# A change to a kernel

A Trainium2 kernel in raw Bass. Each change is traced through the code before it is run; then its result is given, and at the end why.

## The inputs

From the reference program:

~~~python
D_MODEL = 1024
BATCH = 1
SEQ = 256
DEPTH = 1
D_MIX = D_MODEL
N_MIXERS = 4
GROUP_W = D_MIX // N_MIXERS
HEAD_DIM = 64
N_HEADS_GROUP = GROUP_W // HEAD_DIM
QK_SCALE = HEAD_DIM ** -0.5
POOL_WINDOWS = (2, 4, 8, 16)
POOL_CH = GROUP_W // len(POOL_WINDOWS)
MAX_WINDOW = 16
RWKV_DECAY_LORA = 64
RWKV_A_LORA = 64
RWKV_GATE_LORA = 128
RWKV_COLS = 3 * GROUP_W + RWKV_DECAY_LORA + RWKV_A_LORA + RWKV_GATE_LORA
RWKV_GN_EPS = 64e-5
GLA_GATE_LORA = 16
GLA_GATE_TAU = 16.0
GLA_COLS = 4 * GROUP_W + GLA_GATE_LORA
CHUNK = 64
D_IN = GROUP_W + 4 * GROUP_W + RWKV_COLS + GLA_COLS
D_FF = 2816
NORM_EPS = 1e-6
GATE_FLOOR = 1e-30
DEPTH_2 = 2
GRID_W = 64
NA_HEADS = 16
NA_HEAD_DIM = D_MODEL // NA_HEADS
NA_WIN_H = 8
NA_WIN_W = 16
MLA_HEADS = 16
MLA_Q_LORA = D_MODEL // 4
MLA_KV_LORA = D_MODEL // 8
MLA_NOPE = 64
MLA_ROPE = 32
MLA_V = 64
ROPE_THETA = 10000.0
Q_BLOCK = 128
FFN_DIM = 2816
N_EXPERTS = 8
TOP_K = 2
EXPERT_DIM = 1792
_drawn_inputs = setup_inputs
def setup_inputs(seed=0):
    out = dict(first_inputs(seed))
    for name, value in second_inputs(seed + 1).items():
        if name != "x":
            out[name + "_2"] = value
    return out
def setup_inputs(seed=0):
    import zlib
    import numpy as np
    out = dict(_drawn_inputs(seed))
    spreads = {}
    factors = {'pool_b': 6.183,
     'rwkv_k_k': 3.78,
     'rwkv_ln_b': 8.0,
     'na_rpb_2': 4.934,
     'mla_q_norm_2': 8.0,
     'mla_kv_norm_2': 8.0,
     'final_norm_2': 5.563}
    for name, (base, spread) in spreads.items():
        noise = np.random.default_rng([zlib.crc32(name.encode()), seed]).standard_normal(out[name].shape)
        drawn = base * np.exp(spread * noise) if base else spread * noise
        out[name] = __import__('jax').numpy.asarray(drawn.astype(out[name].dtype))
    for name, factor in factors.items():
        out[name] = (out[name] * factor).astype(out[name].dtype)
    return out
~~~

## The kernel

This version passes the check below. Parts that the changes do not touch are left out, as marked.

~~~python
from itertools import zip_longest
from contextlib import ExitStack
import numpy as np
import concourse.bass as bass
from concourse import mybir
F32 = mybir.dt.float32
F32R = mybir.dt.float32r
BF16 = mybir.dt.bfloat16
U32 = mybir.dt.uint32
ALU = mybir.AluOpType
ACT = mybir.ActivationFunctionType
AX_X = mybir.AxisListType.X
# ... lines 13 to 22 left out
SLOTS = P
# ... lines 24 to 101 left out
class Lane:
# ... lines 103 to 106 left out
    def wait(self, *marks):
        for m in marks:
            if m is None:
                continue
            sem, value = m
            if value > 0 and self.seen.get(sem.name, 0) < value:
                self.seen[sem.name] = value
                self.queue.append(lambda e, s=sem, v=value: e.wait_ge(s, v))
    def step(self, make, *after):
        self.wait(*after)
        self.n += 1
        self.queue.append(lambda e: make(e).then_inc(self.sem, 1))
        return self.mark()
# ... lines 120 to 129 left out
def build_program(nc, a, out):
    (_, MAIN), (_, ATT) = shape_constants()
    stack = ExitStack()
    with stack:
# ... lines 134 to 170 left out
        def dma(lane, dst, src, name, *after):
            s = sem("in_" + name)
            lane.wait(*after)
# ... lines 174 to 178 left out
        def meet():
            release()
            for l in (pe, act, dve, pool):
                l.wait(*scratch_free[0])
# ... lines 183 to 199 left out
        act.wait(*m_eps)
        for l in (pe, dve, pool):
            l.wait(got_main)
# ... lines 203 to 209 left out
        def low(e, s, n):
# ... lines 211 to 218 left out
        def fetch_now(src):
# ... lines 220 to 225 left out
            dve.plain(lambda e: low(e, s, nth))
# ... lines 227 to 263 left out
        s_turned, s_xn, s_high, s_low = (sem("xn_" + n) for n in ("turned", "scaled", "high", "low"))
# ... lines 265 to 424 left out
        def ffn(w, n, ada_first, ada_n, parts, following, ada_after=None, weight=None, rolled=False, prelude=None, halved=None,
# ... lines 426 to 555 left out
            def dve_unit(e, j):
                v_mult(e, j - 1)
                v_hlo(e, j - 1)
                low(e, B_, b0[B_] + j)
                low(e, A_, b0[A_] + j + 1)
                if has_ada(j):
                    v_ada(e, j, range(4))
                low(e, C_, b0[C_] + j)
# ... lines 564 to 619 left out
            def dve_ffn(e):
                low(e, C_, b0[C_])
                low(e, A_, b0[A_] + 1)
# ... lines 623 to 628 left out
                low(e, B_, b0[B_] + n - 1)
                if has_ada(n - 1):
                    v_ada(e, n - 1, range(4))
                low(e, A_, b0[A_] + n)
# ... lines 633 to 636 left out
                if following:
                    for s, nth, _ in nexts:
                        low(e, s, nth)
# ... lines 640 to 657 left out
        def linear(chunks, evac, parts, following):
# ... lines 659 to 680 left out
            for c, (src, form) in enumerate(chunks):
                s, nth = fetch(src)
                slots.append(s)
                pe.wait((s_lo[s], nth + 2), marks[c - 3] if c >= 3 else None)
# ... lines 685 to 728 left out
        def fork(flag, m_flag, fits, general):
            lanes = (sp, act, dve, pe, pool)
            for l in lanes:
                l.wait(m_flag)
# ... lines 733 to 781 left out
        chunks = {n: [a[n][c] for c in range(a[n].shape[0])]
                  for n in ("w_in", "w_out", "na_qk", "na_v", "na_o", "mla_o")}
        env |= {"first": first, "chunks": chunks}
        w0 = first["ffn1"][0]
        s_half = [sem("first_half_" + n) for n in ("landed", "high", "low")]
        HALF = CHUNK // 2
        turn[0], uses[0] = 1, 1
        def open_load(e):
            e.dma_start(raw[0][:, 0:HALF], w0[:, 0:HALF]).then_inc(s_half[0], 16)
            e.dma_start(raw[0][:, HALF:], w0[:, HALF:]).then_inc(s_raw[0], 16)
        def open_high(e, i):
            if i == 0:
                e.wait_ge(s_half[0], 16)
                e.activation(whi[0][:, 0:HALF], raw[0][:, 0:HALF], ACT.Copy).then_inc(s_half[1], 1)
            else:
                e.wait_ge(s_raw[0], 16)
                e.activation(whi[0][:, HALF:], raw[0][:, HALF:], ACT.Copy).then_inc(s_hi[0], 1)
        def open_low(e, i):
            if i == 0:
                e.wait_ge(s_half[1], 1)
                e.tensor_tensor(wlo[0][:, 0:HALF], raw[0][:, 0:HALF], whi[0][:, 0:HALF],
                                ALU.subtract).then_inc(s_half[2], 1)
            else:
                e.wait_ge(s_hi[0], 2)
                e.tensor_tensor(wlo[0][:, HALF:], raw[0][:, HALF:], whi[0][:, HALF:],
                                ALU.subtract).then_inc(s_lo[0], 1)
        sp.plain(open_load)
        split_ahead.append((0, 0, w0))
        m = norm([got_x[b] for b, _ in HALVES], None, lambda k: V("norm_ffn1", k), None, False,
                 act_at=[lambda e: (open_high(e, 0), e.wait_ge(*got_vec)), lambda e: open_high(e, 1)],
                 dve_at=[lambda e: (open_low(e, 0), e.wait_ge(*got_vec)), lambda e: open_low(e, 1)])
        ahead(first["ffn1"][1])
        m_cact = act.step(lambda e: e.activation(cact[:, :], vec[:, VEC["c_2"]:VEC["c_2"] + KT], ACT.Silu))
        dve.wait(m_cact)
        got_cst = dma(pool, cst[:, 2 * P:], a["cst"][:, 2 * P:], "cst", m[-1])
        acc = ffn(a["ffn1"], FFN_UNITS, 0, FFN_UNITS, m, chunks["w_in"][:2], halved=s_half[2])
        m = norm(acc, "half", lambda k: V("norm_mix", k), None, True)
        for l in (pe, act, dve, pool):
            l.wait(got_cst)
        acc = token_mixer(env, m)
        m = norm(acc, "plain", lambda k: V("norm_ffn2", k), None, False)
        flat_xn = xn[:, :, :].rearrange("p k t -> p (k t)")
        nf = a["rows"][0:1, :]
        m_nf = dma(pool, flat_xn[:, 0:D], bass.AP(tensor=nf.tensor, offset=nf.offset, ap=[[0, P], [1, D]]),
                   "norm_final", m[-1])
        early = {}
        acc = ffn(a["ffn2"], FFN_UNITS, FFN_UNITS, FFN_UNITS, m, chunks["na_qk"][:2], ada_after=m[-1],
                  also=lambda e, j: early["bias"](e, j))
        def take_mod(layer, pieces):
            b = VEC["b_ada_2"] + layer * MODS
            mt = dve.step(lambda e: e.tensor_tensor(mod[:, layer, :], MODP[:, layer * MODS:(layer + 1) * MODS],
                                                    vec[:, b:b + MODS], ALU.add), (s_adr, pieces))
            for i in (1, 4):
                sl = mod[:, layer, i * KT:(i + 1) * KT]
                mt = dve.step(lambda e, sl=sl: e.tensor_scalar_add(sl, sl, 1.0), mt)
            act.wait(mt)
            dve.wait(mt)
        def M(layer, i):
            return lambda k: mod[:, layer, i * KT + k:i * KT + k + 1]
        take_mod(0, 2 * FFN_UNITS)
        mx = advance(acc, "half", scale_row=flat_xn[:, 0:D], m_scale=m_nf)
        m = norm(mx, None, M(0, 1), M(0, 0), True)
        acc, m_row = neighbourhood(env, early, m)
        m = norm(acc, "row", M(0, 4), M(0, 3), True, row=spare[:, 0:D], m_row=m_row)
        s_kept = sem("second_gate_kept")
        def keep_row(e, m=m):
            e.wait_ge(*m[-1])
            e.activation(flat_xn[:, 0:D], spare[:, D:2 * D], ACT.Copy).then_inc(s_kept, 1)
        acc = ffn(a["ffn3"], FFN_UNITS, 2 * FFN_UNITS, ADA_UNITS - 2 * FFN_UNITS, m, chunks["mla_o"][:2],
                  ada_after=(s_kept, 1), prelude=keep_row)
        take_mod(1, ADA_UNITS)
        m = norm(acc, "row", M(1, 1), M(1, 0), True, row=flat_xn[:, 0:D], m_row=(s_kept, 1))
        acc, m_row, m_row2 = latent(env, m)
        m = norm(acc, "row", M(1, 4), M(1, 3), "alone", row=spare[:, 0:D], m_row=m_row)
        (A_, na, _), (B_, nb, _) = split_ahead
        C_, w_moe = turn[0], a["moe"]
        for s, n, src in ((C_, uses[C_], w_moe[0, 2]), (A_, na + 1, w_moe[1, 0]), (B_, nb + 1, w_moe[1, 1])):
            sp.plain(lambda e, s=s, n=n, src=src: load(e, s, n, src))
        with ExitStack() as ctx:
            row = spare[:, 2 * D:3 * D]
# ... lines 862 to 868 stand in the diff
                    l.wait(mc)
                acc = ffn(a["moe"], EXPERTS * EXPERT_UNITS, 0, 0, parts, [], rolled=True, weight=lambda j: (
                    comb[:, bass.ds(j // EXPERT_UNITS, 1), :] if not isinstance(j, int) else
                    comb[:, j // EXPERT_UNITS:j // EXPERT_UNITS + 1, :]).broadcast_to([P, 2, T]))
                final = sb("final_row", [P, D], ctx=ctx)
                fr = a["rows"][1:2, :]
                m_final = dma(pool, final[:, :], bass.AP(tensor=fr.tensor, offset=fr.offset, ap=[[0, P], [1, D]]),
                              "final_norm", *scratch_free[0])
                finish(acc, "row", row, m_row2, final[:, :], m_final)
            def sparse():
                acc, final, m_final = dispatched(env, ctx, R, row, m_row2)
                finish(acc, None, None, None, final, m_final)
            fork(R["flag"], R["m_flag"], sparse, dense)
        with nc.Block() as block:
            for lane, attach in ((sp, block.sync), (act, block.scalar), (dve, block.vector),
                                 (pe, block.tensor), (pool, block.gpsimd)):
                def run(e, lane=lane):
                    for item in lane.queue:
                        item(e)
                attach(run)
def token_mixer(env, m_in):
    a, sb, bank, pe, act, dve, pool = (env[n] for n in ("a", "sb", "bank", "pe", "act", "dve", "pool"))
    C, V, ident, ones, dma, meet = (env[n] for n in ("C", "V", "ident", "ones", "dma", "meet"))
    linear, square_sum, inv_root, rstd, y = (env[n] for n in ("linear", "square_sum", "inv_root", "rstd", "xn"))
    with ExitStack() as outer:
        p = sb("p", [P, MIX_TILES, T], ctx=outer)
        tok = sb("tok", [P, NB, T], ctx=outer)
        lora = sb("lora", [P, 2, G], ctx=outer)
        g2 = sb("g2", [P, G], ctx=outer)
        gw2 = sb("gw2", [GLA_LORA, G], ctx=outer)
        wga = sb("wga", [P, KT, GLA_LORA], ctx=outer)
        ga = sb("ga", [GLA_LORA, T], ctx=outer)
        wp = sb("wp", [P, GT, P], ctx=outer)
        m_z = pool.step(lambda e: e.memset(lora[:, :, :], 0.0))
        m_zp = pool.step(lambda e: e.memset(wp[:, :, :], 0.0))
        w_lora = [dma(pool, lora[0:64, 0, :], a["rwkv_w2"], "rwkv_w2", m_z),
                  dma(pool, lora[64:128, 1, :], a["rwkv_a2"], "rwkv_a2", m_z),
                  dma(pool, g2[:, :], a["rwkv_g2"], "rwkv_g2"),
                  dma(pool, gw2[:, :], a["gla_w2"], "gla_w2"),
                  dma(pool, wga[:, :, :], a["w_in_ga"], "w_in_ga")]
        w_pool = [dma(pool, wp[i % 2 * 64:i % 2 * 64 + 64, i // 2, i % 2 * 64:i % 2 * 64 + 64],
                      a["pool_w"][i], f"pool_w{i}", m_zp) for i in range(4)]
        unit = outer.enter_context(env["nc"].sbuf_tensor("sb_unit", [P, T], F32))
        m_unit = pool.step(lambda e: e.memset(unit[:, :], 1.0))
        gate = sb("gate", [P, GT, T], ctx=outer)
        lbs = sb("lbs", [P, 6], ctx=outer)
        tmp = sb("tmp", [P, GT, T], ctx=outer)
        gat = ExitStack()
        spare = env["ada_raw"][:, :, :].rearrange("p k n -> p (k n)")
        two = lambda z: z.rearrange("p (k t) -> p k t", k=GT)
        own = {"cumg": sb("cumg", [P, GT, T], ctx=gat)[:, :, :],
               "ex": [sb(f"ex{i}", [P, GT * T], ctx=gat)[:, :] for i in range(2)],
               "qpad": [sb(f"qpad{i}", [P, 2, GT, T], ctx=gat)[:, :, :, :] for i in range(2)],
               "sc": sb("sc", [P, MH, 3, P], ctx=gat)[:, :, :, :], "tok": tok[:, :, :]}
        lent = {"cumg": y[:, 0:2, :], "ex": [y[:, i:i + 2, :].rearrange("p k t -> p (k t)") for i in (2, 4)],
                "sc": spare[:, 0:MH * 3 * P].rearrange("p (h b t) -> p h b t", h=MH, b=3), "tok": y[:, 6:8, :]}
        gate2, tmp2, rstd2 = (two(spare[:, MH * 3 * P + i * GT * T:MH * 3 * P + (i + 1) * GT * T]) for i in range(3))
        for z in (own["sc"], lent["sc"], *own["qpad"]):
            m_zero = pool.step(lambda e, z=z: e.memset(z, 0.0), m_in[-1])
        rstd3 = two(spare[:, 0:GT * T])
        def evac(c, b, m):
            dst = p[:, 2 * c:2 * c + 2, :]
            src = b[:, :].rearrange("p (k t) -> p k t", k=2)
            if c % 2:
                return act.step(lambda e: e.activation(dst, src, ACT.Copy), m)
            return dve.step(lambda e: e.tensor_copy(dst, src), m)
        em = linear([(w, "channels") for w in env["chunks"]["w_in"]], evac, m_in, env["chunks"]["w_out"][:2])
        for k in range(KT):
            mga = pe.step(lambda e, k=k: e.matmul(bank[3][0:GLA_LORA, 0:T], wga[:, k, :], y[:, k, :],
                                                  start=k == 0, stop=k == KT - 1), w_lora[4], m_in[-1])
        mga = act.step(lambda e: e.activation(ga[:, :], bank[3][0:GLA_LORA, 0:T], ACT.Copy), mga)
        meet()
        ready = list(em) + [mga]
        for l in (pe, act, dve, pool):
            l.wait(*ready, *w_lora, *w_pool, m_unit, m_zero)
        lent_q, lent_w = (env["raw"][s][:, :] for s, _, _ in env["split_ahead"])
        half = 2 * GT * T
        lent["qpad"] = [lent_q[:, i * half:(i + 1) * half].rearrange("p (h k t) -> p h k t", h=2, k=GT)
                        for i in range(2)]
        for z in lent["qpad"]:
            m_zero = pool.step(lambda e, z=z: e.memset(z, 0.0))
        pool.wait(m_zero)
# ... lines 951 to 974 left out
        def gated_attention(bufs, banks, q, k, g, vt, dst, *after):
# ... lines 976 to 1006 left out
            def pairs(n):
                w, qz = levels[n], qpad[n % 2]
                lhs, *wait = ready[n]
                for ti in range(GT):
                    bk = bank[b_sc[ti]]
                    for blk in range(NB if w < P else 1):
                        tb = blk if w < P else 1
                        m = MM(bk[:, blk * T:(blk + 1) * T], lhs[:, ti * T + blk * P:ti * T + (blk + 1) * P],
                               qz[:, :, ti, tb * P:(tb + 1) * P], True, True, *wait, copied.get(n - 1))
# ... lines 1016 to 1049 left out
        def ln_floor(dst, src, tmp, *after):
            big = float(2 ** 64)
            m1 = TS(dve, tmp, src, float(2.0 ** -50), big, ALU.is_lt, ALU.mult, *after)
            m2 = STT(src, tmp, 1.0, src, ALU.max, ALU.mult, m1)
            m3 = AC(dst, src, ACT.Ln, m2)
            return STT(dst, tmp, float(-64 * np.log(2.0) / big), dst, ALU.mult, ALU.add, m3)
# ... lines 1056 to 1118 left out
        with ExitStack() as c3:
# ... lines 1120 to 1160 left out
            md = TS(dve, gate[:, :, :], cum[:, :, :], -float(np.exp(-0.5)), None, ALU.mult, None, m6)
# ... lines 1162 to 1180 left out
            dve.wait(lent["end"])
# ... lines 1182 to 1229 left out
            def tile_stages(ti):
# ... lines 1231 to 1296 left out
                for c in (0, 2, 1):
                    if c == 1:
                        pe.wait(m2)
# ... lines 1300 to 1347 left out
        env["sp"].wait(m_gat, m_win)
# ... lines 1349 to 1354 left out
    step, n = ap.ap[-1]
# ... lines 1356 to 1381 left out
        m1 = dve.step(lambda e: e.tensor_scalar(mx[:, i, 0:2], mx[:, i, 0:2], -scale, None, ALU.mult), m1)
# ... lines 1383 to 1462 left out
        m1 = linear([(w, "channels") for w in ch["na_qk"]] + [(w, "tokens") for w in ch["na_v"]],
                    lambda c, b, m: evac_qk(c, b, m) if c < 8 else evac_v(c - 8, b, m), m_in, ch["na_o"][:2])
# ... lines 1465 to 1476 left out
def latent(env, m_in):
# ... lines 1478 to 1481 left out
    with ExitStack() as ctx:
# ... lines 1483 to 1509 left out
        for l in (pe, dve, act, pool):
            l.wait(*got)
# ... lines 1512 to 1526 left out
        m1 = dve.step(lambda e: e.tensor_tensor(kr[rp, :], bank[2][rp, 0:T], A("cos", None, HD, QH), ALU.mult), m)
        m2 = dve.step(lambda e: e.tensor_tensor(k[rp, 0, :], bank[2][rp, T:2 * T], A("sin", None, HD, QH), ALU.mult), m)
        m1 = dve.step(lambda e: e.tensor_tensor(kr[rp, :], kr[rp, :], k[rp, 0, :], ALU.add), m1, m2)
# ... lines 1530 to 1543 left out
        for l in (pe, act, dve):
            l.wait(m_v, m_krot, m_ckv, m_cq)
        pe.wait(*m_pad)
# ... lines 1547 to 1577 left out
        m = attend(env, ctx, "mla", lambda i, qb: (q[:, i, qb * P:(qb + 1) * P], k[:, i, :]),
                   lambda i, kb: v[:, kb, i * HD:(i + 1) * HD], float(QH) ** -0.5, None, [m_kr, m_v], follow)
# ... lines 1580 to 1582 left out
def router(env, ctx, m_row, parts):
# ... lines 1584 to 1594 left out
    full = sb("most_taken", [P, 2], ctx=ctx)
    scr = sb("router_scratch", [P, 1], ctx=ctx)
    flag = sb("flag", [1, 1], mybir.dt.int32, ctx=ctx)
    pick = sb("pick", [P, NB, 4, SLOTS], F32R, ctx=ctx)
# ... lines 1599 to 1604 left out
    (r_logit, r_turned, r_taken, r_pos, r_total, r_exp, r_high, r_plain, r_low, r_scr, r_less, r_rank, r_pick, r_flag,
     r_ghi, r_glo) = (sem("router_" + n) for n in (
        "logits", "turned", "taken", "positions", "totals", "exp", "high", "plain", "low", "tables", "less", "ranks",
        "picks", "flag", "gathered_high", "gathered_low"))
    got = dma(pool, wr[:, :, :], a["router"], "router", *marks)
    def pe_route(e):
# ... lines 1611 to 1615 left out
                             start=n == 0 and b == 0, stop=n == KT - 1, skip_group_check=True)
        l.then_inc(r_logit, 1)
        for i, (b, q) in enumerate(TURNS):
            for kk in range(4):
                l = e.transpose(bank[i][:, kk * P:(kk + 1) * P], xn[:, 4 * q + kk, b * P:(b + 1) * P], ident)
            l.then_inc(r_turned, 1)
        before = C("triangle")
        e.wait_ge(r_taken, 1)
        e.wait_ge(r_less, 1)
        e.matmul(POS[:, 0:E], before, tk[:, 0, :], start=True, stop=True)
        e.matmul(POS[:, E:2 * E], ones, tk[:, 0, :], start=True, stop=False)
        e.matmul(POS[:, E:2 * E], before, tk[:, 1, :], start=False, stop=True).then_inc(r_pos, 1)
        e.wait_ge(r_plain, 2)
        e.matmul(TOTAL, ones, tk[:, 0, :], start=True, stop=False)
        e.matmul(TOTAL, ones, tk[:, 1, :], start=False, stop=True).then_inc(r_total, 1)
        e.wait_ge(r_pick, 4)
        e.wait_ge(r_plain, 4)
        e.wait_ge(r_high, 4)
        for part, count in enumerate((r_ghi, r_glo)):
            for r in range(4):
                if part == 1 and r % 2 == 0:
                    e.wait_ge(r_low, r + 2)
                if part == 0 and r == 3:
                    e.wait_ge(r_flag, 1)
                for kk in range(2):
                    k = 2 * r + kk
                    for b in range(NB):
                        l = e.matmul(GATHER[r][part][:, kk * 2 * SLOTS:(kk + 1) * 2 * SLOTS],
                                     xt[part][:, b, k * P:(k + 1) * P],
                                     pick[:, b, 0:2, :].rearrange("p e t -> p (e t)"),
                                     start=b == 0, stop=b == NB - 1)
                l.then_inc(count, 1)
    def act_route(e):
        e.activation(scr[:, :], env["epss"][:, 0:1], ACT.Exp).then_inc(r_scr, 1)
        e.wait_ge(r_less, 1)
        e.activation(pr[:, :, :], pr[:, :, :], ACT.Exp).then_inc(r_exp, 1)
        for i, (b, q) in enumerate(TURNS):
            e.wait_ge(r_turned, i + 1)
            e.activation(xt[0][:, b, q * 512:(q + 1) * 512], bank[i][:, :], ACT.Copy).then_inc(r_high, 1)
            e.activation(plain[i], bank[i][:, :], ACT.Copy).then_inc(r_plain, 1)
        e.wait_ge(r_scr, 1)
        e.activation(scr[:, :], env["epss"][:, 0:1], ACT.Silu).then_inc(r_scr, 1)
    pe.plain(pe_route)
    act.plain(act_route)
    def TT(o, i0, i1, op, *after):
        return dve.step(lambda e: e.tensor_tensor(o, i0, i1, op), *after)
    wide = lambda z: z[:, :].rearrange("p (b n) -> p b n", n=1).broadcast_to([P, NB, E])
    logit = sb("logits", [P, NB, E], ctx=ctx)
    src = logit[:, :, :]
    other = src.rearrange("p b (n e) -> p b n e", n=1).broadcast_to([P, NB, E, E])
    own = src.rearrange("p b (j n) -> p b j n", n=1).broadcast_to([P, NB, E, E])
    first = C("earlier").rearrange("p (n e j) -> p n e j", n=1, e=E).broadcast_to([P, NB, E, E])
    m = dve.step(lambda e: e.tensor_copy(src, LOGITS.rearrange("p (b e) -> p b e", b=NB)), (r_logit, 1))
    m2 = TT(eq[:, :, :, :], other, own, ALU.is_equal, m)
    m = dve.step(lambda e: e.reduce_max(st[:, :], src, AX_X))
    dve.wait(m)
    dve.plain(lambda e: e.tensor_tensor(pr[:, :, :], src, wide(st), ALU.subtract).then_inc(r_less, 1))
    m1 = TT(gt[:, :, :, :], other, own, ALU.is_gt)
    m2 = TT(eq[:, :, :, :], eq[:, :, :, :], first, ALU.mult, m2)
    m = TT(gt[:, :, :, :], gt[:, :, :, :], eq[:, :, :, :], ALU.add, m1, m2)
    m = dve.step(lambda e: e.reduce_sum(eq[:, :, 0, :], gt[:, :, :, :], AX_X), m)
    dve.wait(m)
    dve.plain(lambda e: e.tensor_scalar(tk[:, :, :], eq[:, :, 0, :], 1.5, None, ALU.is_lt).then_inc(r_taken, 1))
    m = TT(pr[:, :, :], pr[:, :, :], tk[:, :, :], ALU.mult, (r_exp, 1), (r_taken, 1))
    m = dve.step(lambda e: e.reduce_sum(st[:, :], pr[:, :, :], AX_X), m)
    m = dve.step(lambda e: e.reciprocal(st[:, :], st[:, :]), m)
    m_pr = TT(pr[:, :, :], pr[:, :, :], wide(st), ALU.mult, m)
    def v_low(e, i):
        b, q = TURNS[i]
        e.wait_ge(r_plain, i + 1)
        cols = slice(q * 512, (q + 1) * 512)
        e.tensor_tensor(xt[1][:, b, cols], plain[i], xt[0][:, b, cols], ALU.subtract).then_inc(r_low, 1)
    def picks(e, experts):
        for ex in experts:
            for b in range(NB):
                e.tensor_scalar(pick[:, b, ex % 4, :], C("iota"), pos[:, b, ex:ex + 1], None,
                                ALU.is_equal).then_inc(r_pick, 1)
    dve.wait((r_high, 1))
    dve.plain(lambda e: v_low(e, 0))
    m2 = TT(pos[:, :, :], POS.rearrange("p (b e) -> p b e", b=NB), tk[:, :, :], ALU.mult, (r_pos, 1))
# ... lines 1696 to 1702 stand in the diff
        dve.wait((r_high, i + 1))
        dve.plain(lambda e, i=i: v_low(e, i))
    return {"pr": pr, "tk": tk, "xt": xt, "pick": pick, "picks": picks, "r_pick": r_pick, "m_pr": m_pr,
            "flag": flag, "m_flag": (r_flag, 1), "high": (r_high, 4), "plain": (r_plain, 4), "low": (r_low, 4),
            "tables": (r_scr, 2), "gather": GATHER, "gathered": (r_ghi, r_glo)}
def combination(env, R):
    bank, pe, dve, ident = (env[n] for n in ("bank", "pe", "dve", "ident"))
    comb = env["late"][:, 0:EXPERTS * T].rearrange("p (e t) -> p e t", e=EXPERTS)
    for i in range(EXPERTS):
        bk = bank[6 + i // 2 % 2]
        for b in range(NB):
            mm = pe.step(lambda e, i=i, b=b, bk=bk: e.matmul(
                bk[:, (i % 2) * T + b * P:(i % 2) * T + (b + 1) * P],
                R["pr"][:, b, i:i + 1].broadcast_to([P, P]), ident, start=True, stop=True),
                R["m_pr"], mc if i > 3 else None)
        if i % 2:
            mc = dve.step(lambda e, i=i, bk=bk: e.tensor_copy(
                comb[:, i - 1:i + 1, :], bk[:, :].rearrange("p (k t) -> p k t", k=2)), mm)
    return comb, mc
def dispatched(env, ctx, R, row, m_row):
    a, sb, bank, pe, act, dve, sp = (env[n] for n in ("a", "sb", "bank", "pe", "act", "dve", "sp"))
    sem, ident, x, xn, spare = (env[n] for n in ("sem", "ident", "x", "xn", "spare"))
    raw, whi, wlo, s_raw, s_lo, s_used = (env[n] for n in ("raw", "whi", "wlo", "s_raw", "s_lo", "s_used"))
    product, w, halves = env["product"], a["moe"], env["HALVES"]
    sil, h, hhi2, hlo2 = env["sil"][:, 0, :], env["h"][:, 0, :], env["hhi"], env["hlo"]
    y32 = [env[n][:, :, :].rearrange("p k t -> p (k t)") for n in ("sq", "rstd")]
    EU, UNITS, PAIRS = EXPERT_UNITS, EXPERTS * EXPERT_UNITS, EXPERTS // 2
    (A_, na, _), (B_, nb, _) = env["split_ahead"]
    env["split_ahead"].clear()
    C_ = env["turn"][0]
    nc_ = env["uses"][C_]
    xt, pick, pr, picks, r_pick = (R[n] for n in ("xt", "pick", "pr", "picks", "r_pick"))
    r_ghi, r_glo = R["gathered"]
    xg = [sb(f"slots_{n}", [P, 3, KT, SLOTS], F32R, ctx=ctx) for n in ("hi", "lo")]
    yhi, ylo = (sb("outcome_" + n, [P, D], F32R, ctx=ctx) for n in ("hi", "lo"))
    keys = sb("keys", [P, T], F32R, ctx=ctx)
    share = sb("share", [P, 1], ctx=ctx)
    order = [(0, 0), (0, 1)]
    for j in range(UNITS):
        order += [(j + 1, 0), (j + 1, 1)] if j + 1 < UNITS else []
        order.append((j, 2))
    number = {z: c for c, z in enumerate(order)}
    LAST = len(order)
    highs = [whi[A_], whi[B_], whi[C_], sb("whi3", [P, CHUNK], F32R, ctx=ctx)]
    lows = [wlo[A_], wlo[B_], wlo[C_], sb("wlo3", [P, CHUNK], F32R, ctx=ctx)]
    ring = [raw[A_][:, :], raw[B_][:, :], raw[C_][:, :], env["late"][:, 0:CHUNK],
            xn[:, :, :].rearrange("p k t -> p (k t)"), spare[:, 0:CHUNK]]
    NR = len(ring)
    s_ring = [sem(f"moe_landed{r}") for r in range(NR)]
    m_hi, m_lo, m_used = (sem("moe_weights_" + n) for n in ("high", "low", "used"))
    early = {2: (s_raw[A_], 16 * na + 32), 3: (s_raw[B_], 16 * nb + 32), 4: (s_raw[C_], 16 * nc_ + 16)}
    n_silu, n_mult, n_ht, n_hhi, n_hlo = (sem("moe_" + n) for n in ("silu", "mult", "turned", "high", "low"))
    n_gath, n_xhi, n_xlo, n_scat, n_add = (
        sem("moe_" + n) for n in ("gathered", "slots_high", "slots_low", "scattered", "added"))
    n_acc, n_y32, n_yhi, n_ylo, n_kt, n_keys = (
        sem("moe_" + n) for n in ("accumulated", "outcome", "outcome_high", "outcome_low", "keys_turned", "keys_ready"))
    s_final = sem("final_landed")
    ACC, GATE, UP, HT, KEYS = bank[0:2], bank[2], bank[3], bank[4], bank[7]
    GATHER_AT = 9
    def SC(ex, i):
        return (bank[5], bank[6], bank[7], bank[2] if ex == EXPERTS - 1 else bank[5])[i]
    def load(e, c):
        if c >= LAST:
            return
        if c >= NR + 2:
            e.wait_ge(m_lo, c - NR - 1)
        e.dma_start(ring[(c - 2) % NR], w[order[c]]).then_inc(s_ring[(c - 2) % NR], 16)
    def landed(c):
        r, n = (c - 2) % NR, (c - 2) // NR
        return early[c] if c in early else (s_ring[r], 16 * (n + (r > 2)))
    def high(e, c):
        if c < LAST:
            e.wait_ge(*landed(c))
            if c >= 4:
                e.wait_ge(m_used, c - 3)
            elif c == 2:
                e.wait_ge(s_used[C_], nc_ + 1)
            e.activation(highs[c % 4][:, :], ring[(c - 2) % NR], ACT.Copy).then_inc(m_hi, 1)
    def low(e, c):
        if c < LAST:
# ... lines 1783 to 1840 left out
    def p_gather(e, pp, r):
# ... lines 1842 to 1847 left out
        for part in range(2):
            for kk in range(2):
                k = 2 * r + kk
                for b in range(NB):
                    l = e.matmul(bank[5 + part][:, kk * 2 * SLOTS:(kk + 1) * 2 * SLOTS], xt[part][:, b, k * P:(k + 1) * P],
# ... lines 1853 to 1914 left out
    def first_slots(r, part):
        return (xg[part][:, 0:2, 2 * r:2 * r + 2, :],
                R["gather"][r][part][:, :].rearrange("p (k e t) -> p e k t", k=2, e=2))
# ... lines 1918 to 1980 left out
    def dve_moe(e):
# ... lines 1982 to 1985 left out
        low(e, 2)
        low(e, 3)
        v_mult(e, 0)
        low(e, 4)
        for j in range(UNITS):
# ... lines 1991 to 1995 left out
            low(e, 5 + 3 * j)
            if u == 1 and ex > 0:
                v_add(e, ex - 1, (1, 2))
            low(e, 6 + 3 * j)
# ... lines 2000 to 2008 left out
            low(e, 7 + 3 * j)
# ... lines 2010 to 2038 left out
    sp.wait(*env["scratch_free"][0], R["high"], R["plain"])
    act.wait(R["tables"])
    dve.wait(m_row)
    pe.wait(R["low"])
# ... lines 2043 to 2103 left out
~~~

## The check

Each version is built for the chip and then run in the instruction-level simulator with its race detector on. The run must end, and the outputs must be finite and agree with the reference within bounds. A version can fail by a data race, a semaphore race, a deadlock, NaN or inf, wrong values, a read of memory that it has not written, or a refusal by the build. The simulator fills memory that was never written with NaN and refuses most reads of bytes that still belong to an earlier tile. The race detector takes semaphore waits and drains, with what follows from them, as order. Queue order serves between TensorE's matmuls and transposes, except in the row-tile case below; on another engine it does not order a compute instruction's write after an earlier compute instruction's read, whatever the distance. It also counts as data races, when nothing orders them, two engines on one PSUM bank and 32-partition quadrant, reads included; two matmuls from different row tiles of one tiling mode into one bank and quadrant; and two Pool instructions in which different Q7 cores both read or both write the same 16 partitions, the cores being counted from each operand's start partition. A wait on an engine's compute instruction covers its earlier compute instructions. Most reads of SBUF or PSUM bytes last written under another tensor's name are refused, padding included.

## Change 1, to the kernel above

~~~diff
--- before.py
+++ after.py
@@ -862,7 +862,7 @@
             R = router(env, ctx, m_row2, m)
             def dense():
                 comb, mc = combination(env, R)
-                act.wait(R["low"])
+                act.wait(R["low"], (R["gathered"][1], 4))
                 dve.wait(R["low"])
                 parts = split_xn(m)
                 for l in (pe, dve):
@@ -1696,7 +1696,7 @@
     dve.wait(m2)
     dve.plain(lambda e: picks(e, (0, 1)))
     m1 = dve.step(lambda e: e.reduce_max(full[:, 0:1], TOTAL, AX_X), (r_total, 1))
-    m1 = dve.step(lambda e: e.tensor_scalar(full[:, 1:2], full[:, 0:1], float(SLOTS), None, ALU.is_gt), m1)
+    m1 = dve.step(lambda e: e.tensor_scalar(full[:, 1:2], full[:, 0:1], -1.0, None, ALU.is_gt), m1)
     dve.wait(m1)
     dve.plain(lambda e: e.tensor_copy(flag[:, :], full[0:1, 1:2]).then_inc(r_flag, 1))
     for i in range(1, 4):
~~~

### Trace

1. Hunk 1: in `dense()`, `act.wait(R["low"])` gains the mark `(R["gathered"][1], 4)`, which is semaphore `r_glo` at 4. It touches the ACT queue in the dense branch only. Hunk 2: the threshold that makes `full[:, 1:2]` goes from `float(SLOTS)` to `-1.0`. It touches `full`, then `flag`, then the branch taken by `fork`. No shape, bank or buffer is added.

2. What does hunk 2 select? `full[:, 0:1]` is the maximum of `TOTAL`, sums of 0/1 values in `tk` over 256 tokens, so it is at least 0. `is_gt` against -1.0 gives 1.0 always, and `tensor_copy(flag[:, :], full[0:1, 1:2])` makes int32 1. Before, 1 meant that an expert had more than SLOTS tokens, the case the slots cannot hold. The call is `fork(R["flag"], R["m_flag"], sparse, dense)` with parameters `fits, general`, so 1 leads to `dense`. The body of `fork` is left out. The operand is a legal immediate, and `r_flag` still gets its one increment.

3. Is forced dense a wrong result? `combination` spreads `pr`, masked by `tk` and normalised by its sum, over all 8 experts. Unchosen experts weigh 0. The matmul has lhsT[k, m] = pr[k] and rhs the identity, so out[m, n] = pr[n] for every m: the weight of token n in each partition. `comb[:, j // EXPERT_UNITS, :]` picks the row of unit j's expert. This is the same sum as the sparse form, without slots. It is not a stub.

4. Can ACT's new wait hang? `r_glo` is incremented only by `l.then_inc(count, 1)` in `pe_route`, part 1, r = 0, 1, 2, 3: final value 4. That code is queued with `pe.plain(pe_route)` ahead of the fork. It needs `r_pick` 4: `picks(e, (0, 1))` gives 2 experts times 2 blocks = 4. It needs `r_high` and `r_plain` 4, from the four TURNS in `act_route`, queued before the fork. It needs `r_flag` 1 at part 0, r = 3; the DVE sets that before its remaining lows. It needs `r_low` r + 2: 2 at r = 0 and 4 at r = 2; the DVE gives one low at i = 0 and three in `range(1, 4)`. Nothing there depends on ACT's dense work, so the wait ends.

5. Can different increments meet it? All four come from PE in order, with no clear in the printed lines, and 4 is the last value. That wait is definite.

6. What does the wait protect? The gathers read `xt[0]` and `xt[1]` as stationary data. In dense, `split_xn(m)` rebuilds the split activations; whether they share bytes with `xt` is in omitted lines. `R["low"]` at 4 is a DVE mark and does not cover the gathers' reads on PE. With `r_glo` at 4, every gather matmul has completed, so an ACT write over `xt` is ordered.

7. DVE still has only `dve.wait(R["low"])`. Could its write of the low half overtake gathers? Before the split it copies four pairs in `combination`, each waiting on `mm`. Those matmuls stand on PE after all of `pe_route`; matmuls complete in program order by the Trainium skill's TensorE page. The last `mm` therefore covers the gathers' reads. This closes the DVE side without depending on how `split_xn` waits.

8. `comb` lies in `late`, and `plain[i]` might too. ACT's writes there are covered by PE's `e.wait_ge(r_plain, 4)`, DVE's reads by `r_low` 4 before part 1, r = 2. The first copy waits `mm`, after both. Write after read on DVE is closed.

9. Banks in `combination`: i = 0, 1 use bank 6; 2, 3 bank 7; 4, 5 bank 6 with `mc` from i = 3, covering the copy at i = 1; 6, 7 bank 7 with `mc` from i = 5. Router reads: ACT's from `bank[i]` end by `r_plain` 4, the POS read comes before the picks (`r_pick` 4), the TOTAL read before `r_flag`. Gather to combination is PE to PE over 128 partitions. Then `for l in (pe, dve): l.wait(mc)` keeps PE off the banks DVE reads and orders the reads of `comb`.

10. `final_row` is loaded after `scratch_free`. The three loads before the fork fill C, A and B for either branch. The rolled loop of `ffn`, `split_xn` and `finish` are left out; their bytes cannot be checked. Space is unchanged, as both branches were built already.

11. Weighed: the switch forces the general branch, which computes the same function, and the mark closes ACT's overwrite of gather operands. The riskiest newly executed access is that overwrite, closed by `(R["gathered"][1], 4)`. Remaining doubt lies in the unseen rolled path. The forecast is a pass.

Verdict before the run: it passes the check (chance of passing: 73 in 100).

### Result

The version passed the check.

## Why change 1 passed

A near version failed with a data race:

~~~text
RaceCondition: Single-core race (core 0)
WRITE(sb_xhi) without proper synchronization with prior op READ(sb_xhi) which is PE instruction #6449, but this WRITE is only synchronized with PE instructions through #6448.
Prior Instruction I-13687 :  PE Matmult wait:S[router_high]>=4 out=[dt.float32@bank2_set:[[512, 128], [1, 256]]] in=[dt.float32r@sb_pick_set:[[1024, 128], [1, 256]], dt.float32r@sb_xhi_set:[[2048, 128], [1, 128]]] start_tensor_calc=True stop_tensor_calc=False tile_size=(128, 128) tile_position=(0, 0) 
[cut]
~~~

From that version to this one:

~~~diff
--- before.py
+++ after.py
@@ -863,5 +863,5 @@
             def dense():
                 comb, mc = combination(env, R)
-                act.wait(R["low"])
+                act.wait(R["low"], (R["gathered"][1], 4))
                 dve.wait(R["low"])
                 parts = split_xn(m)
~~~

Changing the limit from `float(SLOTS)` to `-1.0` makes the flag 1, because a count is never below 0. The core then takes `dense()`, where `split_xn(m)`, whose body is left out, rewrites the split activations, the high half likely on ACT. The same buffer, `sb_xhi`, is the stationary operand of the router's gather matmuls, queued earlier by `pe_route`.

`R["low"]` is a DVE semaphore. Through the DVE's earlier wait on `r_total` it likely covers PE up to the totals matmuls, but not the gathers.

In the near version ACT waited only on that mark. Its run reports `WRITE(sb_xhi)` against a read by PE instruction #6449, ordered only through #6448. The matmul named waits on `router_high` at 4, reads `sb_pick` and writes bank2: a gather from `xt[0]`. The message does not name the writer; it is likely ACT, since only ACT's wait differs.

The added `(R["gathered"][1], 4)` is `r_glo` at its final value, incremented by the last gather of each `r` in part 1. By the checker's stated rule, a wait on an engine's compute instruction covers its earlier compute instructions, so every gather read precedes the write. The DVE needs no such mark: `combination` makes it wait on matmuls queued after `pe_route`.

In the earlier kernel the dense branch held the same short wait. Likely the test input fitted the slots, so that branch did not run.

On a chip. No chip run of this version is shown, and a pass in the simulator leaves that open.

The trace in hindsight. The forecast was right. Step 6 decided it: `R["low"]` does not cover the gathers' reads on PE, and `r_glo` at 4 puts every gather before ACT's write. Step 4 rightly showed that the wait ends, with `r_pick` 2 × 2 = 4, `r_low` 4 and one `r_glo` increment for each of four `r`. Step 7 closed the DVE side through `mm`.

Step 6 left open whether `split_xn` writes the bytes of `xt`; the near run's message, naming `sb_xhi` as both written and read, settles that for the high half. Steps 2 and 10 rested on the left-out bodies of `fork`, the rolled `ffn` and `finish`; the pass shows no fault in the branch that ran.

To carry over. When a change forces a branch that rewrites a buffer, check that each writing engine is ordered, by waits or drains and what follows from them, after the last reader queued before the branch on each engine that reads the buffer, for instance by a wait on that reader or on a later compute instruction of its engine; a mark for the producer of its data may stop short of those reads.
